# A change to a kernel

A Trainium2 kernel in Tile. Each change is traced through the code before it is run; then its result is given, and at the end why.

## The inputs

From the reference program:

~~~python
D_MODEL = 1024
BATCH = 1
SEQ = 256
DEPTH = 2
GRID_W = 64
CTX_LEN = 256
HEAD_DIM = 64
N_MIXERS = 4
GROUP_W = D_MODEL // N_MIXERS
HEADS = GROUP_W // HEAD_DIM
KV_HEADS_A = HEADS // 2
KV_HEADS_D = HEADS // 2
DIFF_DIM = HEAD_DIM // 2
WINDOW = 128
BLOCK_Q = 128
NA_ROWS = 8
NA_COLS = 16
ROPE_BASE = 10000.0
N_EXPERTS = 16
N_EXPERT_GROUPS = 4
EXPERTS_PER_GROUP = N_EXPERTS // N_EXPERT_GROUPS
TOP_K = 2
D_EXPERT = D_MODEL // 2
MOE_BLOCK = 256
ADA_CHUNKS = 6
EPS = 1e-6
NEG = -1e30
F32 = jnp.float32
COL_SIZES = (HEADS * HEAD_DIM, KV_HEADS_A * HEAD_DIM, KV_HEADS_A * HEAD_DIM,
             HEADS * HEAD_DIM, HEADS * HEAD_DIM, HEADS * HEAD_DIM,
             HEADS * 2 * DIFF_DIM, HEADS * 2 * DIFF_DIM, HEADS * HEAD_DIM,
             HEADS * HEAD_DIM, KV_HEADS_D * HEAD_DIM, KV_HEADS_D * HEAD_DIM)
D_IN = sum(COL_SIZES)
kernel_name = "hybrid_headgroup_diffusion_moe_trunk"
_drawn_inputs = setup_inputs
def setup_inputs(seed: int = 0) -> dict:
    key = jax.random.key(seed)
    ks = jax.random.split(key, 23)
    D = D_MODEL
    def nrm(k, shape, s):
        return jax.random.normal(k, shape, jnp.float32) * s
    def gain(k, shape):
        return 1.0 + 0.02 * jax.random.normal(k, shape, jnp.float32)
    return {
        "x": nrm(ks[0], (BATCH, SEQ, D), 1.0),
        "c": nrm(ks[1], (BATCH, D), 1.0),
        "ctx": nrm(ks[2], (BATCH, CTX_LEN, D), 1.0),
        "c_ctx": nrm(ks[3], (D,), 1.0),
        "ada_w": nrm(ks[4], (DEPTH, D, ADA_CHUNKS * D), 0.25 * D ** -0.5),
        "ada_b": nrm(ks[5], (DEPTH, ADA_CHUNKS * D), 0.02),
        "norm_mix_g": gain(ks[6], (DEPTH, D)),
        "norm_ffn_g": gain(ks[7], (DEPTH, D)),
        "w_in": nrm(ks[8], (DEPTH, D, D_IN), D ** -0.5),
        "qk_g_win": gain(ks[9], (DEPTH, 2, HEAD_DIM)),
        "qk_g_na": gain(ks[10], (DEPTH, 2, HEAD_DIM)),
        "qk_g_diff": gain(ks[11], (DEPTH, 2, DIFF_DIM)),
        "qk_g_gqa": gain(ks[12], (DEPTH, 2, HEAD_DIM)),
        "sink_win": nrm(ks[13], (DEPTH, HEADS), 0.5),
        "rpb_na": nrm(ks[14], (DEPTH, HEADS, 2 * NA_ROWS - 1, 2 * NA_COLS - 1), 0.1),
        "lambda_diff": nrm(ks[15], (DEPTH, 4, DIFF_DIM), 0.1),
        "out_gain": gain(ks[16], (DEPTH, D)),
        "w_out": nrm(ks[17], (DEPTH, D, D), D ** -0.5),
        "router_w": nrm(ks[18], (D, N_EXPERTS), D ** -0.5),
        "router_b": nrm(ks[19], (N_EXPERTS,), 0.01),
        "w_gate": nrm(ks[20], (DEPTH, N_EXPERTS, D, D_EXPERT), D ** -0.5),
        "w_up": nrm(ks[21], (DEPTH, N_EXPERTS, D, D_EXPERT), D ** -0.5),
        "w_down": nrm(ks[22], (DEPTH, N_EXPERTS, D_EXPERT, D), D_EXPERT ** -0.5),
    }
def setup_inputs(seed=0):
    import zlib
    import numpy as np
    out = dict(_drawn_inputs(seed))
    spreads = {}
    factors = {'norm_mix_g': 5.553,
     'norm_ffn_g': 3.436,
     'qk_g_win': 8.0,
     'qk_g_na': 8.0,
     'qk_g_diff': 8.0,
     'qk_g_gqa': 8.0,
     'sink_win': 8.0,
     'rpb_na': 6.792,
     'lambda_diff': 4.655,
     'out_gain': 8.0}
    for name, (base, spread) in spreads.items():
        noise = np.random.default_rng([zlib.crc32(name.encode()), seed]).standard_normal(out[name].shape)
        drawn = base * np.exp(spread * noise) if base else spread * noise
        out[name] = __import__('jax').numpy.asarray(drawn.astype(out[name].dtype))
    for name, factor in factors.items():
        out[name] = (out[name] * factor).astype(out[name].dtype)
    return out
~~~

## The kernel

This version passes the check below. Parts that the changes do not touch are left out, as marked.

~~~python
import math
from contextlib import ExitStack, nullcontext
import numpy as np
import concourse.bass as bass
import concourse.tile as tile
from concourse import mybir
from concourse.ap import dram_disjoint_views
from concourse.masks import make_identity
F32 = mybir.dt.float32
F32R = mybir.dt.float32r
F16 = mybir.dt.float16
BF16 = mybir.dt.bfloat16
I32 = mybir.dt.int32
AF = mybir.ActivationFunctionType
OP = mybir.AluOpType
AX = mybir.AxisListType
D = 1024
L = 2
SEQ = 256
CTX = 256
D_IN = 2560
NE = 16
FF = 512
EPS = 1e-6
NEG = -1e30
CAPS = (96, 64)
NA = 3
NC = (0, 5)
ND = 1
NB = ((4, 5, 7, 3, 6, 8, 2, 1, 0), (1, 3, 4, 0, 5, 2, 6, 7, 8))
PK = dict(c=(0, 16), nmg=(16, 16), og=(32, 16), rw=(48, 128), nfg=(176, 16), ab=(192, 16))
PKN = 208
RW = dict(g=(0, 2 * 448), sink=(896, 8), rb=(904, 16), lam=(920, 256))
RWN = 1176
CN = dict(rope=(0, 2 * 192), bm=(384, 64))
CNN = 448
GROUPS = ("C", "B", "A", "D")
CHUNKS = dict(A=("Aq", "Akv"), B=("Bq", "Bk", "Bv"), C=("Cq", "Ck", "Cv"), D=("Dq", "Dkv"))
ADAN = (0, 3, 5, 5, 4, 4, 5, 5, 4, 5)
CH = dict(Aq=0, Akv=256, Bq=512, Bk=768, Bv=1024, Cq=1280, Ck=1536, Cv=1792, Dq=2048, Dkv=2304)
YC = dict(A=0, B=2, C=4, D=6)
def body(tc, a, dbg=None):
    nc = tc.nc
    ctx = ExitStack()
    V, S, G, PE = nc.vector, nc.scalar, nc.gpsimd, nc.tensor
    def pool(name, bufs=1, space=None, stack=None, side=None):
        kw = {} if space is None else dict(space=space)
        if side is not None:
            kw["side"] = side
        return (stack or ctx).enter_context(tc.tile_pool(name=name, bufs=bufs, reuse_waits="tile", **kw))
# ... lines 51 to 53 left out
    ring_a = pool("ring")
    t4k = pool("t4k")
    ps = pool("ps", space=bass.MemoryType.PSUM)
    def psum(tag):
        return ps.tile([128, 512], F32, name=tag, bufs=dict(mm=2, ada=1, tr=2, S=2, o=1)[tag])
    def prefer(l, *by):
        return tc.high_priority(by[l])
    rots = dict()
    def psum_x(tag, l, n):
        if l == 0:
            return psum(tag)
        rots[tag] = rots.get(tag, 0) + 1
        return psum("ada" if rots[tag] % n == 0 else tag)
# ... lines 67 to 73 left out
    def add_ring(pl, tag, order):
        rings[tag] = pl
        for i in range(len(order)):
            pl.tile([128, 2048], F32, name=f"w{tag}{i}", bufs=1)
        slots_free.extend((tag, i) for i in order)
        pump()
    def add_tile(tag, t):
        fixed[tag, 0] = t
        slots_free.append((tag, 0))
        pump()
    def slot(x):
        return fixed[x] if x in fixed else rings[x[0]].tile([128, 2048], F32, name=f"w{x[0]}{x[1]}", bufs=1)
    def drop_ring(tag):
        assert all(x[0] != tag for x in used)
        slots_free[:] = [x for x in slots_free if x[0] != tag]
    def stream(out, in_):
        with tc.issue_after(state["dma"]) if state["dma"] is not None else nullcontext():
            state["dma"] = nc.sync.dma_start(out, in_).ins
# ... lines 92 to 104 left out
    def next_w(nm):
        if not issued:
            pump()
        n, tag, t = issued.pop(0)
        assert n == nm, (n, nm)
        used.append(tag)
        return t
    def done_w(n=1):
        for _ in range(n):
            slots_free.append(used.pop(0))
        pump()
    ada_q = []
    def jobs_ada(n):
        for _ in range(n):
            l, cg, k = ada_q.pop(0)
            jobs.append((f"ada{l}{cg}", 2048, a["ada_w"][l, 128 * k:128 * k + 128, 2048 * cg:2048 * cg + 2048]))
# ... lines 121 to 126 left out
    def job_in(l, nm):
        jobs.append((f"in{l}{nm}", 256, a["w_in"][l, :, CH[nm]:CH[nm] + 256]))
# ... lines 129 to 151 left out
    pk = const.tile([128, PKN], F32, name="pk")
    nc.scalar.dma_start(pk, a["pk"])
    tab = const.tile([128, 2048], F32, name="tab")
    rw, cn, tri = tab[:, 0:RWN], tab[:, RWN:RWN + CNN], tab[:, RWN + CNN:RWN + CNN + 256]
    def pkv(nm):
        o, n = PK[nm]
        return pk[:, o:o + n]
    def rwv(nm):
        o, n = RW[nm]
        return rw[:, o:o + n]
    scr2 = const.tile([128, 2, 8, 32], F32, name="sc")
    sc, rwp = scr2[:, 0], scr2[:, 1]
    V.memset(sc, 0.0)
    e1 = small.tile([128, 16], F32, name="c_e", bufs=1)
# ... lines 166 to 169 left out
    X = {}
    def load_X(p, src, ts, dma):
        xx = p.tile([128, len(ts), D], F32, name=f"x{ts[0]}")
        for i, t in enumerate(ts):
            X[t] = xx[:, i]
            dma(X[t], src[128 * t:128 * t + 128])
        return xx
    ident = const.tile([128, 128], F32, name="ident")
    make_identity(nc, ident)
    identr = const.tile([128, 128], F32R, name="identr")
    V.tensor_copy(identr, ident)
    sel4 = const.tile([128, 16], F32, name="sel4")
# ... lines 182 to 184 left out
    iot = const.tile([128, 128], F32, name="iot")
    G.iota(iot, pattern=[[1, 128]], base=0, channel_multiplier=0, allow_small_or_imprecise_dtypes=True)
    iot1 = const.tile([128, 128], F32, name="iot1")
    G.iota(iot1, pattern=[[1, 128]], base=1, channel_multiplier=0, allow_small_or_imprecise_dtypes=True)
    pcol = const.tile([128, 1], F32, name="pcol")
    G.iota(pcol, pattern=[[1, 1]], base=0, channel_multiplier=1, allow_small_or_imprecise_dtypes=True)
    mhalf = const.tile([128, 32], F32, name="mhalf")
    V.memset(mhalf, -0.5)
    def late_consts():
        C = {}
        C["upper"] = const.tile([128, 128], BF16, name="upper")
        V.tensor_scalar(C["upper"], iot, pcol, None, op0=OP.is_gt)
        C["ones_b"] = const.tile([128, 128], BF16, name="ones_b")
        V.memset(C["ones_b"], 1.0)
        C["ind2"] = const.tile([128, 2], F32, name="ind2")
# ... lines 200 to 202 left out
        C["sel"] = const.tile([128, 4, 128], F32, name="selm")
# ... lines 204 to 211 left out
        half = C["half"] = const.tile([128, 2], F32, name="half")
# ... lines 213 to 215 left out
        for nm, n, b in (("rep64", 64, 0), ("rep32", 32, 64)):
            C[nm] = const.tile([128, 128], F16, name=nm)
# ... lines 218 to 220 left out
        C["offs"] = const.tile([128, 2], F32, name="offs")
        V.memset(C["offs"][:, 0:1], 1024.0)
        V.memset(C["offs"][:, 1:2], 2048.0)
        C["tid"] = const.tile([128, 4, 2], F32, name="tid")
# ... lines 225 to 227 left out
        C["tok"] = const.tile([128, 2], F32, name="tok")
        for t in range(2):
            V.tensor_scalar(C["tok"][:, t:t + 1], pcol, 128.0 * t, None, op0=OP.add)
        C["tie"] = const.tile([128, 4, 4], F32, name="tie")
# ... lines 232 to 238 left out
    def rsqrt(out, x, d, c=1.0):
        V.tensor_scalar(x, x, 1.0 / (d * c * c), EPS / (c * c), op0=OP.mult, op1=OP.add)
        state["pow"] = G.tensor_tensor(out, x, mhalf[:x.shape[0], :x.shape[1]], op=OP.pow).ins
    modT = [const.tile([128, 2, 32], F32, name=f"modT{l}") for l in range(L)]
    amd = dram.tile([32, 512], F32, name="amd")
    acur = {}
    def ada_step(scr):
        l, cg, k = ada_run.pop(0)
        if k == 0:
            acur["p"] = psum("ada")
            ab = acur["b"] = scr.tile([128, 512], F32, name="abr")
# ... lines 250 to 272 left out
    def ada_block(j, scr):
# ... lines 274 to 281 left out
        ab = scr.tile([128, 512], F32, name="abk", bufs=2)
# ... lines 283 to 290 left out
    def mod_row(l, s, which):
        return ((l * 2 + (which - 2) // 2) * 2 + s) * 4 + 2 * (which % 2)
    def bcast(dst, l, s, which, dma=nc.scalar.dma_start):
        r0 = mod_row(l, s, which)
        dma(dst.rearrange("p (r n) -> p r n", r=2), amd[r0:r0 + 2].unsqueeze(0).to_broadcast([128, 2, 512]))
    T = {}
    lamt = const.tile([128, 4], F32, name="lamt")
    GA = dict(Aq=(0, 64), Ak=(64, 64), Dq=(128, 64), Dk=(192, 64), Cq=(256, 32), Ck=(288, 32), Bq=(320, 64), Bk=(384, 64))
    def gv(l, nm):
        o, n = GA[nm]
        return rw[:, 448 * l + o:448 * l + o + n]
# ... lines 302 to 316 left out
    def lambdas(l):
        lam_init = 0.8 - 0.6 * math.exp(-0.3 * l)
        lp = rwv("lam")[:, 128 * l:128 * l + 128].rearrange("p (a b n) -> p a b n", a=2, b=2)
        t = small.tile([128, 2, 32], F32, name="lm", bufs=1)
        V.tensor_mul(t, lp[:, :, 0], lp[:, :, 1])
        V.tensor_reduce(lamt[:, 0:2], t, axis=AX.X, op=OP.add)
        S.activation(lamt[:, 0:2], lamt[:, 0:2], AF.Exp)
        V.tensor_sub(lamt[:, 2:3], lamt[:, 0:1], lamt[:, 1:2])
        V.tensor_scalar(lamt[:, 3:4], lamt[:, 2:3], lam_init, -1.0, op0=OP.add, op1=OP.mult)
        return lam_init
    def stat(t, scr):
        ss = small.tile([128, 2], F32, name="ss")
        junk = scr.tile([128, 512], F32, name="z", bufs=2).bitcast(BF16)
        S.activation(junk, X[t], AF.Square, accum_out=ss[:, 0:1])
        rsqrt(ss[:, 1:2], ss[:, 0:1], D)
        return ss[:, 1:2]
    def make_hT(l, hTh, hTl, scr, ready):
        gs = small.tile([128, 2, 8], F32, name="gs", bufs=1)
        for s in range(2):
            xns = []
            for t in (2 * s, 2 * s + 1):
                ready(t)
                r = stat(t, scr)
                xn = scr.tile([128, D], F32, name="xn", bufs=4)
# ... lines 341 to 345 left out
            for kp in range(4):
                pt = psum("tr").rearrange("p (k t n) -> p k t n", k=2, t=2)
                f = scr.tile([128, 2, 256], F32, name="hfull", bufs=2)
# ... lines 349 to 359 left out
    SC = 0.125
    cnt = dict(ev=0, lo=0)
    def evac(out, in_, every=3):
        cnt["ev"] += 1
        if cnt["ev"] % every == 0:
            V.tensor_copy(out, in_)
        else:
            S.activation(out, in_, AF.Copy)
    def split_w(nm, pl, tag, bufs):
        w = next_w(nm)
        wp = []
        for q in range(4):
            x = pl.tile([128, 2, 2, 256], F32R, name=tag, bufs=bufs)
            r = w[:, 2 * q:2 * q + 2]
            S.activation(x[:, 0], r, AF.Copy)
            cnt["lo"] += 1
            (G if cnt["lo"] % 4 == 0 else V).tensor_sub(x[:, 1], r, x[:, 0].bitcast(F32))
            wp.append(x)
        done_w()
        return wp
    def products(acc, hT, wp, t, ks, first=True, last=True):
        hh, hl = hT
        c = slice(128 * t, 128 * t + 128)
        for k in ks:
            for i, (lh, rh) in enumerate(((hh, 0), (hl, 0), (hh, 1))):
                PE.matmul(acc, lhsT=lh[:, k, c], rhs=wp[k // 2][:, rh, k % 2], start=first and k == 0 and i == 0,
                          stop=last and k == 7 and i == 2)
    def begin(hT, scr, ws):
        hTh, hTl = hT
        gs = small.tile([128, 2, 8], F32, name="gs", bufs=1)
        xns = []
        def norm(t):
            r = stat(t, scr)
            xn = scr.tile([128, D], F32, name="xn", bufs=4)
            V.tensor_scalar(xn, X[t], r, None, op0=OP.mult)
            xns.append(xn)
# ... lines 396 to 399 left out
        for kp in range(4):
# ... lines 401 to 407 left out
            for s in range(2):
                pt = psum("tr").rearrange("p (k t n) -> p k t n", k=2, t=2)
                f = scr.tile([128, 2, 256], F32, name="hfull", bufs=2)
# ... lines 411 to 426 left out
    class Mixer:
        def __init__(self, l, need_ctx, lam_init):
            self.l, self.need_ctx, self.lam_init = l, need_ctx, lam_init
            self.Vt, self.q, self.k, self.yT = {}, {}, {}, {}
            self.nq = 512 if need_ctx else 256
            self.pending = []
# ... lines 433 to 451 left out
        def flush(self):
            while self.pending:
                self.pending.pop(0)()
        def heads(self, nm, g, nh, d, rope, isq, v=None):
            l, stg = self.l, self.stg
            tiles = list(range(4)) if (not isq or self.need_ctx) else [0, 1]
            W = nh * d
# ... lines 459 to 462 left out
            dst = [self.st.tile([128, 4, nq], F32R, name=tag, bufs=self.nst[tag]) for _ in range(units // 4)]
            def done(t, acc):
                u = stg.tile([128, 256], F32, name="u", bufs=6 if self.need_ctx else 4)[:, :W]
                S.activation(u, acc[:, :W], AF.Copy)
                sq = stg.tile([128, 256], F32, name="sq", bufs=2)[:, :W]
                S.activation(sq, acc[:, :W], AF.Square)
                ss = small.tile([128, 16], F32, name="hss", bufs=4)
# ... lines 470 to 474 left out
                with prefer(self.l, -150, -100):
                    u3 = u.rearrange("p (h d) -> p h d", d=d)
                    if rope and t < 2:
                        t2 = stg.tile([128, 256], F32, name="sq", bufs=2)[:, :W]
# ... lines 479 to 490 left out
                def later():
                    with prefer(self.l, -100, 0):
                        nb = units // 4
                        hb = nh // nb
                        for b in range(nb):
                            uh = u3[:, hb * b:hb * b + hb]
                            sk = stg.tile([128, 4, 128], F32R, name="sk", bufs=3)
# ... lines 498 to 520 left out
        def chunks(self, key):
# ... lines 522 to 525 left out
            v = self.st.tile([128, 4, 256], F32, name="v", bufs=2)
# ... lines 527 to 533 left out
        def scores(self, key, unit_q, units_k, t, k0):
            s = psum("S")
            n = len(units_k)
            for i, uk in enumerate(units_k):
                PE.matmul(s[:, k0:512], lhsT=self.q[key][unit_q // 4][:, unit_q % 4, 128 * t:128 * t + 128],
                          rhs=self.k[key][uk // 4][:, uk % 4, k0:512], start=i == 0, stop=i == n - 1)
            return s
        def put_PT(self, p, k0, PT, cols):
            n = (512 - k0) // 128
            pt = psum("tr").rearrange("p (q n) -> p q n", n=128)
            for i in range(n):
                PE.transpose(pt[:, i], p[:, k0 + 128 * i:k0 + 128 * i + 128], ident)
            evac(PT[:, 0:n, cols:cols + 128], pt[:, :n])
        def soft(self, s, t, k0, key, h, z, scale=-1.0):
            nm = small.tile([128, 4], F32, name="nm")
# ... lines 549 to 552 left out
            if key == "B" and lat:
                bb = self.sm.tile([128, 256], F32, name="bb", bufs=3 if self.need_ctx else 2)
# ... lines 555 to 568 left out
            p = self.sm.tile([128, 512], F32, name="p", bufs=4)
# ... lines 570 to 574 left out
        def attend(self, key, st):
# ... lines 576 to 581 left out
            Z = small.tile([128, 8], F32, name="Z", bufs=2)
            sq = self.sm.tile([128, 512], F32, name="sqo", bufs=1)
            oT = self.sm.tile([128, 512], F32, name="oT", bufs=1)
            for j in range(2):
                PTs = [self.sm.tile([128, 4, 256], F32, name="PT", bufs=self.nPT) for _ in range(2)]
                for tt in range(2):
                    for c in range(2):
# ... lines 589 to 595 left out
                        else:
                            cs = -(32 ** -0.5)
                            p = self.soft(self.scores(key, 2 * h, [2 * h], t, k0), t, k0, key, h, z, cs)
                            lr = small.tile([128, 2], F32, name="lr")
# ... lines 600 to 617 left out
            zr = small.tile([128, 8], F32, name="zr", bufs=2)
            V.reciprocal(zr, Z)
            n2 = small.tile([128, 8], F32, name="n2", bufs=2)
# ... lines 621 to 623 left out
            r = small.tile([128, 8], F32, name="go", bufs=2)
# ... lines 625 to 634 left out
            fs = small.tile([8, 128], F32, name="fs", bufs=2)
# ... lines 636 to 640 left out
            if key not in self.yT:
                n = 0 if self.need_ctx else GROUPS.index(key) % 2
                if n == 0:
                    self.yt = t4k.tile([128, 2, 2, 256], F32, name="t4k", bufs=4)
# ... lines 645 to 650 left out
        def out_pass(self, keys, w, ts, gate, scr, eng):
            for t in ts:
                for h in range(2):
# ... lines 654 to 658 left out
                    z = scr.tile([128, 512], F32, name="z", bufs=2)
# ... lines 660 to 663 left out
    h2d = [dram.tile([512 - 256 * l, D], F32, name=f"h2d{l}") for l in range(L)]
    yd = [dram.tile([1024 - 512 * l, D], F32, name=f"yd{l}") for l in range(L)]
    x1d = dram.tile([256, D], F32, name="x1d")
    EQ = (nc.gpsimd, nc.gpsimd)
    class Moe:
        def __init__(self, l, tiles, pers, scr):
            self.l, self.tiles, self.scr = l, tiles, scr
            nt = self.nt = len(tiles)
            CAP = self.CAP = CAPS[l]
            self.posm = pers.tile([128, nt, NE], F32, name="posm")
            self.mx = pers.tile([128, 2], F32, name="mx")
            self.mxi = pers.tile([1, 1], I32, name="mxi")
            self.persistent(pers)
            self.score = scr.tile([128, nt, 16], F32, name="score")
            ns = nt // 2
            self.gs = pers.tile([128, ns, 8], F32, name="gs")
            self.rwm, self.cb = [], scr.tile([128, ns, 16], F32, name="cb")
            for s in range(ns):
                V.scalar_tensor_tensor(self.gs[:, s], modT[l][:, s, 24:32], 1.0, pkv("nfg")[:, 8 * l:8 * l + 8],
                                       op0=OP.add, op1=OP.mult)
                rwm = scr.tile([128, 8, 32], F32, name=f"rwm{s}")
# ... lines 685 to 690 left out
                cc = scr.tile([16, 128], F32, name="cc")
# ... lines 692 to 695 left out
        def persistent(self, pers):
            nt, CAP = self.nt, self.CAP
            self.wts = pers.tile([128, nt, 2], F32, name="wts")
            self.idx_g = pers.tile([CAP, NE], I32, name="idxg")
            self.idx64 = pers.tile([128, NE], I32, name="idx64")
            self.idx32 = pers.tile([128, NE], I32, name="idx32") if CAP > 64 else None
            self.idv = pers.tile([128, nt, NE, 2], F16, name="idv")
            self.isl = pers.tile([128, 2, 2, NE], F32, name="isl")
# ... lines 704 to 706 left out
            nfg = scr.tile([128, D], F32, name="h2", bufs=3)
            nc.scalar.dma_start(nfg, bass.AP(tensor=a["norm_ffn_g"].tensor, offset=a["norm_ffn_g"].offset + l * D,
                                             ap=[[0, 128], [1, D]]))
            for s in range(2):
                gb = self.gb[s] = scr.tile([128, D], F32, name=f"gb{s}")
                sb = self.sb[s] = scr.tile([128, D], F32, name=f"sb{s}")
# ... lines 713 to 715 left out
        def keep(self, i, t, r):
            h2 = self.scr.tile([128, D], F32, name="h2", bufs=3)
            nc.scalar.activation(h2, X[t], AF.Copy, scale=r)
            G.tensor_tensor(h2, h2, self.gb[t // 2], op=OP.mult)
            G.tensor_tensor(h2, h2, self.sb[t // 2], op=OP.add)
            nc.sync.dma_start(h2d[self.l][128 * i:128 * i + 128], h2)
        def token_tile(self, t):
# ... lines 723 to 725 left out
            xT = scr.tile([128, 8, 128], F32, name="h2T", bufs=1)
# ... lines 727 to 736 left out
            lg = scr.tile([128, 128], F32, name="lg", bufs=2)
# ... lines 738 to 743 left out
        def route(self):
# ... lines 745 to 750 left out
            sel = scr.tile([128, nt, 16], F32, name="sel")
            V.tensor_add(sel, score, rwv("rb").unsqueeze(1).to_broadcast([128, nt, 16]))
            def rank(src, g, nm):
                d = scr.tile([128, 512], F32, name="z", bufs=2)[:, :nt * g * 16].rearrange("p (n i j) -> p n i j", i=4, j=4)
                V.tensor_sub(d, src.unsqueeze(2).to_broadcast([128, nt * g, 4, 4]),
                             src.unsqueeze(3).to_broadcast([128, nt * g, 4, 4]))
                V.tensor_tensor(d, d, C["tie"].unsqueeze(1).to_broadcast([128, nt * g, 4, 4]), op=OP.is_gt)
                rk = scr.tile([128, nt * g, 4], F32, name="r" + nm)
                V.tensor_reduce(rk, d, axis=AX.X, op=OP.add)
                return rk
# ... lines 761 to 763 left out
            gsc = scr.tile([128, nt * 4], F32, name="gsc")
# ... lines 765 to 768 left out
            Mb = scr.tile([128, nt, 16], BF16, name="Mb")
            M = scr.tile([128, nt, 16], F32, name="M")
            oh = scr.tile([128, 2, nt, 16], F32, name="oh")
# ... lines 772 to 787 left out
        def tables(self, oh, M, pp):
# ... lines 789 to 793 left out
            wv = scr.tile([128, 2, nt, 16], F32, name="wv")
            w2 = scr.tile([128, 2, nt], F32, name="w2")
            wsum = scr.tile([128, nt], F32, name="wsum")
            def rest():
                V.tensor_mul(wv, oh, score.unsqueeze(1).to_broadcast([128, 2, nt, 16]))
                V.tensor_reduce(w2, wv, axis=AX.X, op=OP.add)
                V.tensor_add(wsum, w2[:, 0], w2[:, 1])
                V.reciprocal(wsum, wsum)
                V.tensor_mul(self.wts.rearrange("p t k -> p k t"), w2, wsum.unsqueeze(1).to_broadcast([128, 2, nt]))
                V.tensor_reduce(self.mx[:, 0:1], pp[:, n16:n16 + 16], axis=AX.X, op=OP.max)
                V.tensor_copy(self.mxi, self.mx[0:1, 0:1])
            self.rest = rest
        def slot_batch(self, e0, n):
# ... lines 807 to 813 left out
            dd = scr.tile([128, 8], F16, name="dd", bufs=2)
# ... lines 815 to 824 left out
        def start(self):
            self.slot_batch(0, 2)
            self.gsl = []
            for i in range(2):
                gt = t4k.tile([128, D], F32, name="t4k", bufs=4)
                G.memset(gt, 0.0)
                self.gsl.append(gt)
                self.gather(gt[:self.CAP], self.idx_g[:, i:i + 1])
        def slots(self, n, pos_ap, idv_ap, p_i, scr):
            nt = self.nt
            for i in range(nt):
                o_ = scr.tile([128, 128], F16, name="ohs", bufs=4)
                V.tensor_scalar(o_[:, :n], iot1[:, :n], pos_ap(i), None, op0=OP.is_equal)
                PE.matmul(p_i, lhsT=o_[:, :n], rhs=idv_ap(i), start=i == 0, stop=i == nt - 1)
        def gather(self, gt, ix):
            G.indirect_dma_start(out=gt, out_offset=None, in_=h2d[self.l][:, :],
                                 in_offset=bass.IndirectOffsetOnAxis(ap=ix, axis=0),
                                 bounds_check=128 * self.nt - 1, oob_is_err=False)
        def scatter(self, ix, y, parts, view=None):
            yo, n = (yd[self.l] if view is None else self.ydv[view]), 256 * self.nt
            if view is not None and view >= 2 * NE - 2:
                yo, n = yo[:768], 768
            state["sc"] = G.indirect_dma_start(out=yo.rearrange("r (h n) -> (r h) n", h=parts),
                                 out_offset=bass.IndirectOffsetOnAxis(ap=ix, axis=0),
                                 in_=y, in_offset=None, bounds_check=n * parts - 1, oob_is_err=False).ins
        def to_xT(self, gt, n):
            xT = self.p2.tile([128, 8, 128], F32, name="xT", bufs=2)[:, :, :n]
            for hk in range(2):
                pt = psum("tr").rearrange("p (q n) -> p q n", n=128)
                for k in range(4):
                    PE.transpose(pt[:, k, :n], gt[:n, 512 * hk + 128 * k:512 * hk + 128 * k + 128], ident[:n, :n])
                evac(xT[:, 4 * hk:4 * hk + 4], pt[:, :, :n], every=2)
            return xT
        def tokens(self, e):
            xT = self.to_xT(self.gsl[e % 2], self.CAP)
            if e == 0:
                self.slot_batch(2, 2)
            if e + 2 < NE:
                self.gather(self.gsl[e % 2][:self.CAP], self.idx_g[:, e + 2:e + 3])
            return xT
        def first(self, e, between=None):
            l, CAP = self.l, self.CAP
            xT = self.xt.pop(e)
            pa = psum("mm")
            pb = psum(("ada", "o")[e % 2]) if CAP > 64 else None
            for hk in range(2):
                w = [next_w(f"e{l}"), next_w(f"e{l}")]
                for k in range(4):
                    for c in range(2):
                        PE.matmul(pa[64 * c:64 * c + 64], lhsT=xT[:, 4 * hk + k, 0:64], rhs=w[c][:, k],
                                  start=hk == 0 and k == 0, stop=hk == 1 and k == 3)
                if CAP > 64:
                    for k in range(4):
                        for c in range(4):
                            PE.matmul(pb[32 * c:32 * c + 32, 0:256], lhsT=xT[:, 4 * hk + k, 64:96],
                                      rhs=w[c // 2][:, k, 256 * (c % 2):256 * (c % 2) + 256],
                                      start=hk == 0 and k == 0, stop=hk == 1 and k == 3)
                done_w(2)
                if hk == 0 and between is not None:
                    between()
            return pa, pb
        def tk(self):
            t = t4k.tile([128, D], F32, name="t4k", bufs=4)
            self.sg2 = t[64:128, 0:256]
            return t[0:64, 0:512], t[0:64, 512:1024]
        def wide(self):
            t = t4k.tile([128, D], F32, name="t4k", bufs=4)
            return t[:, 0:512], t[:, 512:1024]
        def hidden(self, pa, pb):
            p2 = self.p2
            sg, h = self.tk()
            S.activation(sg, pa[0:64], AF.Silu)
            V.tensor_mul(h, sg, pa[64:128])
            pt = psum("tr").rearrange("p (q n) -> p q n", n=64)
            n = 4
            for k in range(4):
                PE.transpose(pt[:, k], h[:, 128 * k:128 * k + 128], ident[0:64, 0:64])
            if pb is not None:
                h2 = p2.tile([64, 256], F32, name="hh2", bufs=2)
                S.activation(self.sg2, pb[0:64, 0:256], AF.Silu)
                V.tensor_mul(h2, self.sg2, pb[64:128, 0:256])
                for k in range(2):
                    PE.transpose(pt[:, 4 + k], h2[:, 128 * k:128 * k + 128], ident[0:64, 0:64])
                n = 6
            hT = p2.tile([128, 8 if self.CAP > 64 else 4, 64], F32, name="hT", bufs=2 if self.CAP > 64 else 1)
            S.activation(hT[:, :n], pt[:, :n], AF.Copy)
            self.hT = hT
# ... lines 912 to 931 left out
        def gates(self, e):
            g = self.p2.tile([128, 768], F32, name="gsel", bufs=2)
            for i, h in ((0, slice(0, 512)), (1, slice(512, 768)))[:2 if self.CAP > 64 else 1]:
                S.activation(g[:, h], self.g5[1][:, h], AF.Copy, scale=self.isl[:, i, 1, e:e + 1])
                V.scalar_tensor_tensor(g[:, h], self.g5[0][:, h], self.isl[:, i, 0, e:e + 1], g[:, h],
                                       op0=OP.mult, op1=OP.add)
            return g
        def store(self, e, py, py2):
            p2 = self.p2
            g = self.gates(e)
            y = p2.tile([128, 512], F32, name="y", bufs=2)
            V.tensor_mul(y, py, g[:, 0:512])
            self.scatter(self.idx64[:, e:e + 1], y, 2, 2 * e)
            if py2 is not None:
                y2 = p2.tile([128, 256], F32, name="y2", bufs=2)
                state["y"] = V.tensor_mul(y2, py2[:, 0:256], g[:, 512:768]).ins
                self.scatter(self.idx32[:, e:e + 1], y2, 4, 2 * e + 1)
        def experts(self, p2):
            self.p2, self.xt = p2, {}
            self.start()
            self.fetch(0)
            p = self.first(0, lambda: self.fetch(1))
            for e in range(NE):
                if e % 4 == 0 and e + 4 < NE:
                    self.slot_batch(e + 4, 4)
                q = self.next(e, p)
                self.second(e)
                if e == NE - 1:
                    self.early = {t: t4k.tile([128, D], F32, name="t4k", bufs=4) for t in range(2)}
                    for t in range(2):
                        with tc.issue_after(state["sc"]):
                            EQ[t].dma_start(self.early[t], self.rows(t, 0))
                p = q
        def fetch(self, e):
            if e < NE:
                self.xt[e] = self.tokens(e)
        def next(self, e, p):
            def between():
                self.hidden(*p)
                self.fetch(e + 2)
            if e + 1 < NE:
                return self.first(e + 1, between)
            self.hidden(*p)
        def overflow(self):
            l, nt, CAP, p2 = self.l, self.nt, self.CAP, self.p2
            state["dma"] = None
            v = nc.values_load(self.mxi[:1, :1], min_val=0, max_val=512)
            with tc.If(v > CAP):
                ecol = p2.tile([128, 1], F32, name="ecol")
                V.memset(ecol, 0.0)
                with tc.For_i(0, NE, 1) as ei:
                    eq = p2.tile([128, 16], F32, name="eq")
                    V.tensor_scalar(eq, iot[:, 0:16], ecol, None, op0=OP.is_equal)
                    V.tensor_scalar(ecol, ecol, 1.0, None, op0=OP.add)
                    pe_ = p2.tile([128, nt, 16], F32, name="pe_")
                    eqb = eq.unsqueeze(1).to_broadcast([128, nt, 16])
                    V.tensor_mul(pe_, self.posm, eqb)
                    pos = p2.tile([128, nt], F32, name="pos")
                    V.tensor_reduce(pos, pe_, axis=AX.X, op=OP.add)
                    idc = p2.tile([128, nt, 2], F16, name="idc")
                    for k in range(2):
                        V.tensor_mul(pe_, self.idv[:, :, :, k], eqb)
                        idf = p2.tile([128, nt], F32, name="idf")
                        V.tensor_reduce(idf, pe_, axis=AX.X, op=OP.add)
                        V.tensor_copy(idc[:, :, k], idf)
                    for b in range(-(-(128 * nt - CAP) // 128)):
                        posb = p2.tile([128, nt], F32, name="posb")
                        V.tensor_scalar(posb, pos, -float(CAP + 128 * b), None, op0=OP.add)
                        pi = psum("o")
                        self.slots(128, lambda i: posb[:, i:i + 1], lambda i: idc[:, i], pi[:, 0:2], p2)
                        ix = p2.tile([128, 2], I32, name="ix")
                        V.tensor_add(ix, pi[:, 0:2], C["offs"])
                        self.gather(self.gsl[0], ix[:, 0:1])
                        y = self.general(ei, self.to_xT(self.gsl[0], 128))
                        for c in range(2):
                            h = slice(512 * c, 512 * c + 512)
                            z = p2.tile([128, 512], F32, name="y", bufs=2)
                            for s, op in enumerate((OP.is_ge, OP.is_lt)):
                                ms = p2.tile([128, 1], F32, name="ms")
                                V.tensor_scalar(ms, ix[:, 1:2], 512.0, None, op0=op)
                                g = p2.tile([128, 512], F32, name="wk", bufs=2)
                                r = mod_row(l, s, 5) + c
                                nc.sync.dma_start(g, amd[r:r + 1].to_broadcast([128, 512]))
                                if s:
                                    V.scalar_tensor_tensor(z, g, ms, z, op0=OP.mult, op1=OP.add)
                                else:
                                    V.tensor_scalar(z, g, ms, None, op0=OP.mult)
                            V.tensor_mul(y[:, h], y[:, h], z)
                        self.scatter(ix[:, 1:2], y, 1)
        def general(self, ei, xT):
            l, p2 = self.l, self.p2
            pgs = []
            for nm in ("w_gate", "w_up"):
                pg = psum("mm")
                for k in range(8):
                    wk = p2.tile([128, 1, 512], F32, name="wk", bufs=2)
                    nc.sync.dma_start(wk, a[nm][l, bass.ds(ei, 1), 128 * k:128 * k + 128].rearrange("e p n -> p e n"))
                    PE.matmul(pg, lhsT=xT[:, k], rhs=wk[:, 0], start=k == 0, stop=k == 7)
                pgs.append(pg)
            sg, h = self.wide()
            S.activation(sg, pgs[0], AF.Silu)
            V.tensor_mul(h, sg, pgs[1])
            pt = psum("tr").rearrange("p (q n) -> p q n", n=128)
            for k in range(4):
                PE.transpose(pt[:, k], h[:, 128 * k:128 * k + 128], ident)
            hT = p2.tile([128, 4, 128], F32, name="hT", bufs=2)
            S.activation(hT, pt, AF.Copy)
            y = p2.tile([128, D], F32, name="yo")
            for hf in range(2):
                py = psum("S")
                for f in range(4):
                    wk = p2.tile([128, 1, 512], F32, name="wk", bufs=2)
                    nc.sync.dma_start(wk, a["w_down"][l, bass.ds(ei, 1), 128 * f:128 * f + 128,
                                                      512 * hf:512 * hf + 512].rearrange("e p n -> p e n"))
                    PE.matmul(py, lhsT=hT[:, f], rhs=wk[:, 0], start=f == 0, stop=f == 3)
                V.tensor_copy(y[:, 512 * hf:512 * hf + 512], py)
            return y
        def rows(self, t, k):
            r = 512 * (1 - t // 2) + 256 * (1 - k) + 128 * (t % 2)
            return yd[self.l][r:r + 128]
        def combine(self, t, scr):
# ... lines 1053 to 1055 left out
            for k in range(2):
                if k not in yy:
                    yy[k] = scr.tile([128, D], F32, name="yy", bufs=6)
# ... lines 1059 to 1064 left out
    class MoeOnChip(Moe):
        def persistent(self, pers):
            self.tw = pers.tile([128, self.nt, NE, 2], F32, name="tw")
            self.ms = pers.tile([128, self.nt, NE], F32, name="ms")
            self.cnt = pers.tile([128, NE], F32, name="cnt")
            self.wsum = pers.tile([128, self.nt], F32, name="wsum")
            self.h2s = {}
        def keep(self, i, t, r):
            hi, lo = self.h2s[i] = [t4k.tile([128, D], F32R, name="t4k", bufs=4) for _ in range(2)]
            S.activation(hi, X[t], AF.Copy, scale=r)
            if i == 0:
                V.scalar_tensor_tensor(lo, X[t], r, hi.bitcast(F32), op0=OP.mult, op1=OP.subtract)
                return
            for c in range(2):
                h = slice(512 * c, 512 * c + 512)
                z = self.scr.tile([128, 512], F32, name="zn", bufs=2)
                G.tensor_scalar(z, X[t][:, h], r, None, op0=OP.mult)
                G.tensor_sub(lo[:, h], z, hi[:, h].bitcast(F32))
        def modulated(self, xT, px, d):
            sc, sh = self.gs[:, 0, d:d + 1], modT[self.l][:, 0, 16 + d:17 + d]
            if d % 2:
                V.tensor_scalar(xT, px, sc, sh, op0=OP.mult, op1=OP.add)
            else:
                S.activation(xT, px, AF.Identity, bias=sh, scale=sc)
# ... lines 1089 to 1096 left out
            def rest():
                V.tensor_reduce(wsum, ms, axis=AX.X, op=OP.add)
                V.reciprocal(wsum, wsum)
                V.tensor_mul(tw[:, :, :, 1], ms, wsum.unsqueeze(2).to_broadcast([128, nt, 16]))
                V.tensor_reduce(self.mx[:, 0:1], self.cnt, axis=AX.X, op=OP.max)
                V.tensor_copy(self.mxi, self.mx[0:1, 0:1])
            self.rest = rest
        def batch(self, e0):
            p2, nt, n = self.p2, self.nt, 4
            OH = []
            for t in range(nt):
                o = p2.tile([128, n, 2, 64], F32R, name=f"OH{t}")
# ... lines 1109 to 1112 left out
            xT = p2.tile([128, 8, 64 * n], F32, name="xTb")
# ... lines 1114 to 1126 left out
        def weights(self, e0):
            p2, nt, n, OH = self.p2, self.nt, 4, self.OH
            pw = psum("S")
            for e in range(n):
                for t in range(nt):
                    PE.matmul(pw[:, 8 * e:8 * e + 2], lhsT=OH[t][:, e].rearrange("p c x -> p (c x)").bitcast(F32),
                              rhs=self.tw[:, t, e0 + e], start=t == 0, stop=t == nt - 1)
            sw = p2.tile([128, n, 3], F32, name="sw", bufs=2)
            V.tensor_copy(sw[:, :, 0:2], pw[:, 0:8 * n].rearrange("p (e x) -> p e x", x=8)[:, :, 0:2])
            V.tensor_scalar(sw[:, :, 2:3], sw[:, :, 0:1], -128.0, None, op0=OP.add)
            for e in range(n):
                self.sw[e0 + e] = sw[:, e]
        def fetch(self, e):
            pass
        def tk(self):
            return self.sgh[64:128], self.sgh[0:64]
        def wide(self):
            t = self.p2.tile([128, D], F32, name="sgh")
            return t[:, 0:512], t[:, 512:1024]
        def store(self, e, py, py2):
            p2, nt = self.p2, self.nt
            sw = self.sw[e]
            oT = p2.tile([128, nt, 128], F32R, name="oTb")
# ... lines 1150 to 1152 left out
            ys = p2.tile([128, 2, 512], F32R, name="ys")
# ... lines 1154 to 1158 left out
            def add():
                for t in range(nt):
                    for c in range(2):
                        PE.matmul(self.acc[t, c], lhsT=oT[:, t], rhs=ys[:, c], start=False, stop=e == NE - 1)
            self.todo.append(add)
        def experts(self, p2):
            self.p2, self.xt = p2, {}
            self.sw, self.todo = {}, []
            self.sgh, self.y = scr2.rearrange("p a k n -> p (a k n)"), C["sel"].rearrange("p a n -> p (a n)")
            self.batch(0)
            p = self.first(0)
            tags = ["ada", "o", "S", "tr"]
            self.acc = {(t, c): psum(tags[2 * t + c]) for t in range(2) for c in range(2)}
            with tc.issue_after(self.last):
                for (t, c), acc in self.acc.items():
                    PE.matmul(acc, lhsT=ident, rhs=X[t][:, 512 * c:512 * c + 512], start=True, stop=False)
            self.rest()
            self.weights(0)
            add_tile("x", xx.rearrange("p t n -> p (t n)"))
            for e in range(NE):
                q = self.next(e, p)
                if e % 4 == 2 and e + 2 < NE:
                    self.batch(e + 2)
                while self.todo and q:
                    self.todo.pop(0)()
                self.second(e)
                if e % 4 == 2 and e + 2 < NE:
                    self.weights(e + 2)
                p = q
            while self.todo:
                self.todo.pop(0)()
        def finish(self, p2):
            self.p2 = p2
            x = slot([y for y in slots_free if y[0] == "a"][0])
            for t in range(self.nt):
                X[t] = x[:, D * t:D * t + D]
                for c in range(2):
# ... lines 1196 to 1198 left out
                    else:
                        S.activation(X[t][:, h], self.acc[t, c], AF.Copy)
            self.overflow()
            for t in range(self.nt):
                (nc.sync, nc.scalar)[t].dma_start(a["out"][128 * t:128 * t + 128], X[t])
        def overflow(self):
            nt, CAP, p2 = self.nt, self.CAP, self.p2
            state["dma"] = None
            v = nc.values_load(self.mxi[:1, :1], min_val=0, max_val=512)
            with tc.If(v > CAP):
                ecol = p2.tile([128, 1], F32, name="ecol")
                V.memset(ecol, 0.0)
                with tc.For_i(0, NE, 1) as ei:
                    eq = p2.tile([128, 16], F32, name="eq")
                    V.tensor_scalar(eq, iot[:, 0:16], ecol, None, op0=OP.is_equal)
                    V.tensor_scalar(ecol, ecol, 1.0, None, op0=OP.add)
                    eqb = eq.unsqueeze(1).to_broadcast([128, nt, 16])
                    pe_ = p2.tile([128, nt, 16], F32, name="pe_")
                    pos = p2.tile([128, nt, 2], F32, name="pos")
                    for k, src in enumerate((self.posm, self.tw[:, :, :, 1])):
                        V.tensor_mul(pe_, src, eqb)
                        V.tensor_reduce(pos[:, :, k], pe_, axis=AX.X, op=OP.add)
                    for b in range(-(-(128 * nt - CAP) // 128)):
                        posb = p2.tile([128, nt], F32, name="posb")
                        V.tensor_scalar(posb, pos[:, :, 0], -float(CAP + 128 * b), None, op0=OP.add)
                        OH = []
                        for t in range(nt):
                            o = p2.tile([128, 128], F32, name=f"OH{t}")
                            V.tensor_scalar(o, iot1, posb[:, t:t + 1], None, op0=OP.is_equal)
                            OH.append(o)
                        xT = p2.tile([128, 8, 128], F32, name="xTb")
                        for d in range(8):
                            px = psum("mm")[:, 0:128]
                            for i in range(2 * nt):
                                PE.matmul(px, lhsT=self.h2s[i % nt][i // nt][:, 128 * d:128 * d + 128].bitcast(F32),
                                          rhs=OH[i % nt], start=i == 0, stop=i == 2 * nt - 1)
                            self.modulated(xT[:, d], px, d)
                        y = self.general(ei, xT)
                        for t in range(nt):
                            V.tensor_scalar(OH[t], OH[t], pos[:, t, 1:2], None, op0=OP.mult)
                            pt = psum("mm")[:, 0:128]
                            PE.transpose(pt, OH[t], ident)
                            ot = p2.tile([128, 128], F32, name="oTb", bufs=2)
                            V.tensor_copy(ot, pt)
                            for c in range(2):
                                h = slice(512 * c, 512 * c + 512)
                                pz = psum("mm")
                                PE.matmul(pz, lhsT=ot, rhs=y[:, h], start=True, stop=True)
                                z = p2.tile([128, 512], F32, name="y", bufs=2)
                                g = p2.tile([128, 512], F32, name="y", bufs=2)
                                r = mod_row(self.l, 0, 5) + c
                                nc.sync.dma_start(g, amd[r:r + 1].to_broadcast([128, 512]))
                                V.tensor_mul(z, pz, g)
                                V.tensor_add(X[t][:, h], X[t][:, h], z)
# ... lines 1253 to 1255 left out
    C = {}
    for l in range(L):
        need_ctx = l < L - 1
        tiles = list(range(4)) if need_ctx else [0, 1]
        P, Q = sides[l], sides[1 - l]
        stP, stQ = ExitStack(), ExitStack()
        T["ropes"] = pool(f"rt{l}", stack=stP, side=P).tile([128, 2, 2, 320], F32, name="ropes")
        ap_ = pool(f"ada{l}", stack=stP, side=P)
        hp = pool(f"hT{l}", stack=stP, side=P)
        hT = [hp.tile([128, 8, 512], F32R, name=f"hT{i}") for i in range(2)]
        ws = pool(f"ws{l}", stack=stP, side=P)
        stg = pool(f"stg{l}", stack=stP, side=P)
        with ExitStack() as st4:
# ... lines 1269 to 1273 left out
            else:
                make_hT(l, *hT, hs, lambda t: moe.combine(t, fin))
        if l == 0:
            C.update(late_consts())
# ... lines 1278 to 1307 left out
        for s in range(len(tiles) // 2):
            gate[s] = scr.tile([128, D], F32, name=f"gate{s}") if need_ctx else t4k.tile([128, D], F32, name="t4k", bufs=4)
            bcast(gate[s], l, s, 2, dma)
        add_ring(ring_c, "c", range(NC[l]))
        moe = (Moe if l < L - 1 else MoeOnChip)(l, tiles, pers, scr)
        for st in range(2 if need_ctx else 1):
            m.attend(g, st)
# ... lines 1315 to 1318 left out
        for _ in m.out_pass(GROUPS[:-1], w, tiles, gate, scr, G):
# ... lines 1320 to 1322 left out
        for t in m.out_pass((g,), w, tiles, gate, scr, V):
            moe.token_tile(t)
        done_w()
        moe.route()
        if l < L - 1:
            moe.rest()
        stR.close()
        if l == L - 1:
            add_tile("t", tab)
        stM = ExitStack()
        p2 = pool(f"moe{l}", stack=stM, side=P)
        if l < L - 1:
            moe.g5 = {}
            for s in range(len(tiles) // 2):
                g = moe.g5[s] = p2.tile([128, 768], F32, name=f"g5{s}")
                r = mod_row(l, s, 5)
                for c in range(4):
                    if c < 2:
                        nc.sync.dma_start(g[64 * c:64 * c + 64, 0:512], amd[r + c:r + c + 1].to_broadcast([64, 512]))
                    nc.sync.dma_start(g[32 * c:32 * c + 32, 512:768],
                                        amd[r + c // 2:r + c // 2 + 1, 256 * (c % 2):256 * (c % 2) + 256].to_broadcast([32, 256]))
        else:
            moe.gate = p2.tile([128, 512], F32, name="gh")
            for c in range(2):
                r = mod_row(l, 0, 5) + c
                nc.scalar.dma_start(moe.gate[64 * c:64 * c + 64], amd[r:r + 1].to_broadcast([64, 512]))
        with ExitStack() as stE:
            moe.experts(pool(f"moee{l}", stack=stE, side=P))
            if l < L - 1:
                moe.overflow()
        drop_ring("c")
        drop_ring("b")
        stB.close()
        if l == L - 1:
            moe.finish(pool("ov", side=Q))
        if l < L - 1:
            fin = pool(f"fin{l}", stack=stM, side=P)
    stM.close()
    stX.close()
    ctx.close()
def _rope_tables():
    p = np.arange(256)
    row, col = (p // 64).astype(np.float32), (p % 64).astype(np.float32)
    def table(h):
        half = h // 2
        inv = (np.float32(10000.0) ** (-np.arange(half, dtype=np.float32) / np.float32(half))).astype(np.float32)
        cs, sn = [], []
        for pos in (row, col):
            ang = (pos[:, None] * inv).astype(np.float32).astype(np.float64)
            c, s = np.cos(ang), np.sin(ang)
            cs += [c, c]
            sn += [-s, s]
        return np.concatenate(cs + sn, axis=1).astype(np.float32)
    t64, t32 = table(32), table(16)
    return np.concatenate([t64, t32], axis=1)
def _constants():
    cn = np.zeros((128, CNN), np.float32)
    r = _rope_tables()
    cn[:, 0:192], cn[:, 192:384] = r[:128], r[128:]
    qc = np.arange(128) % 64
    cs = np.clip(qc - 8, 0, 48)
    kc = np.arange(64)
    ok = (kc[None] >= cs[:, None]) & (kc[None] < cs[:, None] + 16)
    cn[:, 384:448] = np.where(ok, 0.0, 1e30)
    return cn
# ... lines 1388 to 1392 left out
    def put(nm, v):
        pk[:, PK[nm][0]:PK[nm][0] + v.shape[1]] = v
# ... lines 1395 to 1428 left out
def _perm():
    idx = []
    for c in range(8):
        base = (c // 2) * 256
        j = c % 2
        for p in range(128):
            hh, d = p // 64, p % 64
            h = 2 * hh + j if c // 2 in (0, 3) else 2 * j + hh
            idx.append(base + 64 * h + d)
    return np.array(idx)
_NAMES = ["xc", "pk", "rows", "cn", "rpbt", "ada_w", "ada_b", "w_in", "w_out", "norm_ffn_g", "w_gate", "w_up", "w_down"]
def kernel(**inputs):
# ... lines 1441 to 1446 left out
    for name in _NAMES:
        arr = lay[name]
        arrays[f"in_{name}_dram"] = arr
        args[name] = nc.dram_tensor(f"in_{name}_dram", arr.shape, mybir.dt.from_np(arr.dtype), kind="ExternalInput").ap()
    args["out"] = nc.dram_tensor("out_0_dram", (SEQ, D), F32, kind="ExternalOutput").ap()
# ... lines 1452 to 1456 left out
~~~

## The check

Each version is built for the chip and then run in the instruction-level simulator with its race detector on. The run must end, and the outputs must be finite and agree with the reference within bounds. A version can fail by a data race, a semaphore race, a deadlock, NaN or inf, wrong values, a read of memory that it has not written, or a refusal by the build. The simulator fills memory that was never written with NaN and refuses most reads of bytes that still belong to an earlier tile. Tile gives a tile its slot at its first write; tiles of one tag take their slots in the order in which the code first writes them, while other ready work may be reordered; a deadlock over slots is found when the kernel is built. The race detector takes semaphore waits and drains, with what follows from them, as order. Queue order serves between TensorE's matmuls and transposes, except in the row-tile case below; on another engine it does not order a compute instruction's write after an earlier compute instruction's read, whatever the distance. It also counts as data races, when nothing orders them, two engines on one PSUM bank and 32-partition quadrant, reads included; two matmuls from different row tiles of one tiling mode into one bank and quadrant; and two Pool instructions in which different Q7 cores both read or both write the same 16 partitions, the cores being counted from each operand's start partition. A wait on an engine's compute instruction covers its earlier compute instructions. Most reads of SBUF or PSUM bytes last written under another tensor's name are refused, padding included.

## Change 1, to the kernel above

~~~diff
--- before.py
+++ after.py
@@ -888,7 +888,7 @@
             self.sg2 = t[64:128, 0:256]
             return t[0:64, 0:512], t[0:64, 512:1024]
         def wide(self):
-            t = t4k.tile([128, D], F32, name="t4k", bufs=4)
+            t = self.ow
             return t[:, 0:512], t[:, 512:1024]
         def hidden(self, pa, pb):
             p2 = self.p2
@@ -949,6 +949,7 @@
         def experts(self, p2):
             self.p2, self.xt = p2, {}
             self.start()
+            self.overflow()
             self.fetch(0)
             p = self.first(0, lambda: self.fetch(1))
             for e in range(NE):
@@ -975,6 +976,7 @@
         def overflow(self):
             l, nt, CAP, p2 = self.l, self.nt, self.CAP, self.p2
             state["dma"] = None
+            gt, self.ow = (t4k.tile([128, D], F32, name="t4k", bufs=4) for _ in range(2))
             v = nc.values_load(self.mxi[:1, :1], min_val=0, max_val=512)
             with tc.If(v > CAP):
                 ecol = p2.tile([128, 1], F32, name="ecol")
@@ -1001,8 +1003,9 @@
                         self.slots(128, lambda i: posb[:, i:i + 1], lambda i: idc[:, i], pi[:, 0:2], p2)
                         ix = p2.tile([128, 2], I32, name="ix")
                         V.tensor_add(ix, pi[:, 0:2], C["offs"])
-                        self.gather(self.gsl[0], ix[:, 0:1])
-                        y = self.general(ei, self.to_xT(self.gsl[0], 128))
+                        G.memset(gt, 0.0)
+                        self.gather(gt, ix[:, 0:1])
+                        y = self.general(ei, self.to_xT(gt, 128))
                         for c in range(2):
                             h = slice(512 * c, 512 * c + 512)
                             z = p2.tile([128, 512], F32, name="y", bufs=2)
@@ -1348,8 +1351,6 @@
                 nc.scalar.dma_start(moe.gate[64 * c:64 * c + 64], amd[r:r + 1].to_broadcast([64, 512]))
         with ExitStack() as stE:
             moe.experts(pool(f"moee{l}", stack=stE, side=P))
-            if l < L - 1:
-                moe.overflow()
         drop_ring("c")
         drop_ring("b")
         stB.close()
~~~

### Trace

1. Hunks in order.
 - `wide`: `t = self.ow` replaces a fresh `t4k` tile, [128, 1024] F32.
 - `experts`: `self.overflow()` moves between `self.start()` and `self.fetch(0)`.
 - `overflow`: two `t4k` tiles, `gt` and `self.ow`, are named before `values_load`.
 - Loop: `G.memset(gt, 0.0)` is added; gather and `to_xT` use `gt` instead of `self.gsl[0]`.
 - Driver: the old call after `experts` goes.

2. Which class runs the moved call? `MoeOnChip` defines its own `experts`, `wide` and `overflow`; its `overflow` is called from `finish`. Only layer 0 changes: nt=4, CAP=96. No path reads `self.ow` in layer 1.

3. Are the branch's operands written by then? `self.mxi` comes from `rest()`, and the driver runs `moe.route()` then `moe.rest()` for l=0 before `moe.experts`. `self.p2` is set on the first line of `experts`. `posm` and `idv` come from routing (`route` and `tables` are partly left out), and `slot_batch(0, 2)` already follows routing. `C["offs"]` is made in `late_consts`, and `amd` rows for mod 5 are already loaded into `g5` before `experts`. `general` reads weights straight from DRAM, not through the ring.

4. Slots of `t4k`, four in all. Layer 0 has `need_ctx`, so each of four groups takes one `yt`; their printed use ends with the out passes. Then `gsl[0]` and `gsl[1]` are memset in `start`: two slots. `gt` is first written by `G.memset(gt, 0.0)`, `ow` by `S.activation(sg, ...)`: third and fourth. Does the first `tk()` then wait for ever? `gt` and `ow` have no accessor after the branch, so both are released with it, and `hidden(0)` comes later in code. The trips e=0 and 7 then see two `gsl` plus rotating `tk` tiles, as before. At e=15 the two `early` tiles follow `hidden(15)` in tag order; `gsl[0]` was last read for e=14, `gsl[1]` for e=15. No tile waits on a later one.

5. Both tiles are named outside the If and first written inside a For_i. A slot is given at first write, so the slot would be taken inside the body. All accesses lie inside too; on the skipped path nothing was written. How the release is placed when the name is made outside is builder detail, and remains a small risk.

6. Contents of `gt`: trips b=0..3 (ceil(416/128)=4) each memset all 128 rows, then gather; out-of-bounds rows stay zero, and `to_xT(gt, 128)` reads written bytes. Memset on Pool targets SBUF, which is legal. The gather after it and the next memset after the transposes are conflicts on one tile, which the builder tracks. `ow`: columns 0:512 are written by Silu and 512:1024 by the multiply before the transposes read them.

7. PSUM: the branch uses `o`, `mm`, `tr`, `S`, all allocated per use; `first(0)` takes `mm` and `ada` afterwards. An `ada` accumulation, if open, is not touched. Tags in `p2` (`y`, `wk`, `hT`, `yo`) keep their shapes, so no space grows.

8. Weight streams: `state["dma"] = None` now falls before `first(0)`, so streams after the block start a fresh chain, and those already issued went into slots whose readers are earlier in code. `pump` is left out. At the tail the chain simply continues. `state["sc"]`, if set in the branch, is overwritten by `store` for expert 0 onwards before the e=15 `issue_after`.

9. What did the removed block order? It stood between expert scatters and `combine`. Could `combine` now read `yd` too early? The `early` DMA in the old code already reads `self.rows(t, 0)` directly after view scatters, and `yo[:768]` is narrowed for expert 15 so that rows 768–1023 escape a dependence; the views are therefore tracked against row reads. Remaining rows get the same tracking (`combine` is partly left out). Pool addresses freed by `stE` are guarded by tile waits.

10. Values: the overflow scatter `self.scatter(ix[:, 1:2], y, 1)` writes rows for positions above CAP; experts write positions up to CAP. Rows are distinct, so order does not change results. Moving it first also puts it before the `early` reads, which formerly preceded it. With v ≤ 96 the branch is skipped.

11. Weighing: no fault follows from the printed lines. The riskiest access is `G.memset(gt, 0.0)`, taking a third `t4k` slot inside the block with `gsl` held; `bufs=4` with exactly two `gsl` tiles plus `gt` and `ow` closes it. Should that accounting fail, a slot deadlock at build would be first. The forecast is a pass.

Verdict before the run: it passes the check (chance of passing: 70 in 100).

### Result

The version passed the check.

## Why change 1 passed

A near version deadlocked:

~~~text
DeadlockException: Deadlock detected!
Tile wb5_5421 (needed by I-5422, InstDMACopy from kernel.py::91) is waiting for a slot of tag 'wb5' (without tag= or offset=, a tile's tag is its name) of pool 'ringb0' (bufs=1); all of that tag's slots are held by wb5_4265.
Tile t4k_4755 (needed by I-4707, BassTileConditionalBlock from kernel.py::980) is waiting for a slot of tag 't4k' (without tag= or offset=, a tile's tag is its name) of pool 't4k' (bufs=4); only 2 of that tag's slots are held (by t4k_4683, t4k_4688), but this control-flow block can't start until as many are free as its body uses.
[cut]
~~~

From that version to this one:

~~~diff
--- before.py
+++ after.py
@@ -889,5 +889,5 @@
             return t[0:64, 0:512], t[0:64, 512:1024]
         def wide(self):
-            t = t4k.tile([128, D], F32, name="t4k", bufs=4)
+            t = self.ow
             return t[:, 0:512], t[:, 512:1024]
         def hidden(self, pa, pb):
@@ -977,4 +977,5 @@
             l, nt, CAP, p2 = self.l, self.nt, self.CAP, self.p2
             state["dma"] = None
+            gt, self.ow = (t4k.tile([128, D], F32, name="t4k", bufs=4) for _ in range(2))
             v = nc.values_load(self.mxi[:1, :1], min_val=0, max_val=512)
             with tc.If(v > CAP):
@@ -1003,5 +1004,4 @@
                         ix = p2.tile([128, 2], I32, name="ix")
                         V.tensor_add(ix, pi[:, 0:2], C["offs"])
-                        gt = t4k.tile([128, D], F32, name="t4k", bufs=4)
                         G.memset(gt, 0.0)
                         self.gather(gt, ix[:, 0:1])
~~~

The riskiest place is the demand for `t4k` slots by the conditional block, now met while `self.gsl` holds two of the four. The near version's message states the rule: the block "can't start until as many are free as its body uses". It names `t4k_4755`, needed by the block, with only two slots held, by `t4k_4683` and `t4k_4688`, likely the two `gsl` tiles. Two were therefore free, and the body wanted more.

That body made a fresh tile at each `gt = t4k.tile(...)` inside `for b in range(-(-(128 * nt - CAP) // 128))`, which is four trips at nt=4 and CAP=96, and another in each call of `wide`: eight tiles in the traced body. How the builder turns tiles into slots is not printed. The first kernel passed with four `wide` tiles in its block while `self.gsl[0]`, which that block uses, held one of the four slots, so tiles of one body can share a slot. Here two free slots were too few.

The passing version names two tiles once, `gt, self.ow = (t4k.tile(...) for _ in range(2))`, and every trip reuses them, with `t = self.ow` in `wide`. Two used plus two held equals `bufs=4`. The `wb5` line in the message is likely a consequence: a weight copy waiting for a ring slot whose release lies behind the blocked code.

The near version's failure came at build, so nothing of it reached a chip.

The trace in hindsight. The forecast was right. Steps 4 and 11 carry it: two `gsl` tiles plus `gt` and `ow` fill `bufs=4`, and a slot deadlock at build was named as the alternative. The rule that a block waits until its whole need is free was not stated.

Step 5's "the slot would be taken inside the body" leaves out what the message states: the block itself can't start until as many slots are free as its body uses. Step 11 leaves out the same at "taking a third `t4k` slot inside the block". The result settles step 5's doubt about tiles named outside the If.

Step 8's `pump` and step 9's `combine` rest on left-out lines. Step 9's claim that views are tracked against row reads is an inference; the pass found no race there.

To carry over. When a Tile conditional block moves to a place where other tiles of its tag are live, bound the slots of that tag that its body uses (at most the distinct tiles its unrolled body uses, also those named outside it, since tiles of one body can share a slot), add those held by tiles that it does not use, and compare with `bufs`: before it starts, the block needs all its slots free or already held by tiles that it uses.
